# A change to a kernel

A Trainium2 kernel in raw Bass. Each change is traced through the code before it is run; then its result is given, and at the end why.

## The inputs

From the reference program:

~~~python
D_MODEL = 1024
BATCH = 1
SEQ = 512
DEPTH = 1
CHUNK = 64
Q_BLOCK = 128
MIX_WIDTH = D_MODEL
CONV_CH = MIX_WIDTH // 2
CONV_K = 31
N_HEADS = 8
V_HEAD_DIM = (MIX_WIDTH - CONV_CH) // N_HEADS
QK_NOPE_DIM = 64
QK_ROPE_DIM = 32
QK_HEAD_DIM = QK_NOPE_DIM + QK_ROPE_DIM
Q_LORA_RANK = D_MODEL // 4
KV_LORA_RANK = D_MODEL // 8
ROPE_THETA = 10000.0
IN_WIDTH = 2 * CONV_CH + Q_LORA_RANK + KV_LORA_RANK + QK_ROPE_DIM
N_GROUPS = 4
EXPERTS_PER_GROUP = 8
N_EXPERTS = N_GROUPS * EXPERTS_PER_GROUP
TOP_K = 2
D_EXPERT = D_MODEL // 4
EPS = 1e-6
DEPTH_2 = 2
HEAD_DIM = 64
SWA_Q_HEADS = 8
SWA_KV_HEADS = 2
SWA_G = SWA_Q_HEADS // SWA_KV_HEADS
DSA_Q_HEADS = 8
DSA_KV_HEADS = 1
DSA_G = DSA_Q_HEADS // DSA_KV_HEADS
IDX_HEADS = 8
IDX_DIM = 32
TOPK_MAX = 256
WINDOW = 128
BLOCK = 128
PLE_DIM = 256
MIX_WIDTH_2 = (SWA_Q_HEADS + DSA_Q_HEADS) * HEAD_DIM
D_FF = -(-(8 * D_MODEL) // (3 * 256)) * 256
DN_ALPHA = (2 * DEPTH_2) ** 0.25
DN_BETA = (8 * DEPTH_2) ** -0.25
NEG = -1e30
def setup_inputs(seed=0):
    out = dict(first_inputs(seed))
    for name, value in second_inputs(seed + 1).items():
        if name != "x":
            out[name + "_2"] = value
    return out
def setup_inputs(seed=0):
    import zlib
    import numpy as np
    out = dict(_drawn_inputs(seed))
    spreads = {}
    factors = {'b_ada': 4.89,
     'norm_mix': 8.0,
     'conv_b': 8.0,
     'conv_ln_g': 8.0,
     'conv_ln_b': 8.0,
     'q_a_norm': 8.0,
     'kv_a_norm': 8.0,
     'q_norm': 8.0,
     'k_norm': 8.0,
     'norm_ffn': 7.461,
     'b_group': 64.0,
     'b_expert': 8.0,
     'attn_sinks_2': 8.0,
     'idx_k_g_2': 64.0,
     'idx_k_b_2': 64.0}
    for name, (base, spread) in spreads.items():
        noise = np.random.default_rng([zlib.crc32(name.encode()), seed]).standard_normal(out[name].shape)
        drawn = base * np.exp(spread * noise) if base else spread * noise
        out[name] = __import__('jax').numpy.asarray(drawn.astype(out[name].dtype))
    for name, factor in factors.items():
        out[name] = (out[name] * factor).astype(out[name].dtype)
    return out
~~~

## The kernel

This version passes the check below. Parts that the changes do not touch are left out, as marked.

~~~python
from contextlib import ExitStack
import numpy as np
# ... lines 3 to 9 stand in the diff
S, D = 512, 1024
T, C8 = S // P, D // P
CONV, TAPS = 512, 31
# ... lines 13 to 16 left out
QR, KR = D // 4, D // 8
# ... lines 18 to 22 left out
FE = D // 4
# ... lines 24 to 26 left out
FF = 2816
FC = FF // P
PLE = 256
# ... lines 30 to 34 left out
SLOT = C8 * 2 * FE + 2 * D
XCOLS = 2 * S + P
ROUNDS = S // P
ARENA = 53200
# ... lines 39 to 44 stand in the diff
TURNED = [("qi", 0), ("qi", 1), ("ki", 0), ("ka", 0), ("ka", 1), ("qa", 0), ("qa", 1), ("qa", 2), ("qa", 3),
          ("kb", 0), ("qb", 0), ("qb", 1), ("qb", 2), ("qb", 3)]
UNITS = [(kind, t, h) for kind in "ab" for t in range(T) for h in range(8)]
TAKEN = -3e38
PICKS = KTOP // 8
class Banks:
    def __init__(self, before=None):
        self.before = before or [0] * 8
# ... lines 53 to 55 left out
    def take(self, key, bank=None, among=8):
        if bank is None:
            bank = self.next % among
            self.next = bank + 1
        self.where[key] = (bank, self.uses[bank])
        self.uses[bank] += 1
class Chain:
    def __init__(self, eng, sem):
        self.eng, self.sem, self.n = eng, sem, 0
# ... lines 65 to 67 left out
    def settle(self):
        self.eng.wait_ge(self.sem, self.n)
# ... lines 70 to 72 left out
    def restart(self):
        self.eng.sem_clear(self.sem)
# ... lines 75 to 91 left out
        for half in range(2):
# ... lines 93 to 112 left out
        for half in range(2):
# ... lines 114 to 124 left out
def plan_layer(before):
    b = Banks(before)
    for t in range(T):
        for half in range(2):
# ... lines 129 to 151 left out
    for t in range(T):
        for half in range(2):
            b.take(("mix", t, half))
        if t:
            for half in range(2):
                b.take(("x1T", t - 1, half))
# ... lines 158 to 160 left out
        for half in range(2):
            b.take(("pp", t, half))
    for half in range(2):
        b.take(("x1T", T - 1, half))
    for t in range(T):
        for half in range(2):
            b.take(("pg", t, half))
    for t in range(T):
# ... lines 169 to 178 stand in the diff
            if dt == BF16:
                ap = arena[:, off:off + n // 2].bitcast(BF16)
            elif dt == I32:
                ap = ap.bitcast(I32)
            if len(shape) == 2:
                return ap.rearrange("p (a b) -> p a b", a=shape[0])
            if len(shape) == 3:
                return ap.rearrange("p (a b c) -> p a b c", a=shape[0], b=shape[1])
            if len(shape) == 4:
                return ap.rearrange("p (a b c d) -> p a b c d", a=shape[0], b=shape[1], c=shape[2])
            return ap
        cursor = [0]
        def new(*shape, dt=F32):
            o = cursor[0]
            n = int(np.prod(shape))
            cursor[0] += (n + 1) // 2 if dt == BF16 else n
            cursor[0] += cursor[0] % 2
            return at(o, *shape, dt=dt)
        def sem(name):
            return ctx.enter_context(nc.semaphore(name))
        bank = [ctx.enter_context(nc.psum_tensor(f"bank{n}", [P, 512], F32)) for n in range(8)]
# ... lines 200 to 241 left out
        end_small, cursor[0] = cursor[0], first_small
# ... lines 243 to 255 left out
        lrs = new(T)
        assert cursor[0] <= end_small
# ... lines 258 to 263 stand in the diff
        base = cursor[0]
        rt0 = base
        ada_w = [at(base, C8, 512), at(base + 4096, C8, 512)]
        w_out = at(base, C8, D)
        off = base + 8192
# ... lines 269 to 303 left out
        H0 = cursor[0] - C8 * S - T * D
# ... lines 305 to 312 left out
        off = base + 4 * SLOT
# ... lines 314 to 351 left out
        dest = route(2, T, 2, dt=I32)
        slots_f = route(P)
        slots_i = route(P, dt=I32)
        idx_now = route(4, dt=I32)
        offB = base
        rest = IN2 - (IN2 - QI)
        w_in2 = [at(offB + C8 * rest, C8, IN2 - QI)]
        o = offB
# ... lines 360 to 362 left out
        assert FC * S <= C8 * rest
        o = offB
        turned = {}
        for key in TURNED[3:]:
            turned[key] = at(o, S)
            o += S
# ... lines 369 to 389 stand in the diff
            o += S
        IX = at(o, 3, S)
# ... lines 392 to 394 left out
        O2 = at(H0, 2, T, 512)
# ... lines 396 to 402 left out
        class Use:
# ... lines 404 to 412 left out
            def read(self, eng, key, i=0):
                n, u = self.b.where[key]
                eng.wait_ge(bank_full[n], self.b.before[n] + u + 1 + i * self.b.uses[n])
                return bank[n]
            def free(self, ins, key):
                ins.then_inc(bank_free[self.b.where[key][0]], 1)
            def evacuated(self, eng, key, i=0):
                n, u = self.b.where[key]
                eng.wait_ge(bank_free[n], self.b.before[n] + u + 1 + i * self.b.uses[n])
# ... lines 422 to 426 left out
        u2 = Use(b2)
        class Sig:
            def __init__(self, name, per):
                self.sem, self.per, self.n = sem(name), per, 0
            def inc(self, ins):
                ins.then_inc(self.sem, 1)
                self.n += 1
            def wait(self, eng, layer, k):
                eng.wait_ge(self.sem, layer * self.per + k)
# ... lines 436 to 443 left out
        s_apart = sem("apart")
# ... lines 445 to 508 left out
        d_pg = sem("w_pg_loaded")
        d_sm = sem("layer_small_loaded")
        d_ln1 = sem("ln1_loaded")
# ... lines 512 to 518 stand in the diff
        s_w1 = sem("second_rows_weighted")
        y_ix = Sig("index_scores_added", 3 * IXH)
        y_sel = Sig("selected", 3)
        y_neg = Sig("negated_max2", 64)
        y_pv = Sig("values_weighted2", 56)
        y_sinkd = Sig("sink_differences", T)
        y_sinke = Sig("sink_exponentials", T)
        y_mst = Sig("ln1_stats", T)
        y_mrs = Sig("ln1_rstd", T)
        y_x1 = Sig("ln1_done", T)
        y_ple = Sig("ple_done", 2 * T)
# ... lines 530 to 535 stand in the diff
        s_cmb = sem("combine_own")
        s_out = sem("out_stored")
        link_pe, link_dve, link_act, link_pool = sem("pe_own"), sem("dve_own"), sem("act_own"), sem("pool_own")
        slot_table = nc.dram_tensor("slot_table", (NE * S, 1), F32, kind="Internal").ap()
        sorted_rows = nc.dram_tensor("sorted_rows", (2 * S, D), F32, kind="Internal").ap()
        expert_rows = nc.dram_tensor("expert_rows", (2 * S, D), F32, kind="Internal").ap()
        block = ctx.enter_context(nc.Block())
        SMALL = 0
        def apart(eng):
            eng.sem_inc(s_apart, 1)
# ... lines 546 to 548 left out
        def weighted2(eng, n, l):
            kind, t, h = UNITS[n]
            if h == 7:
# ... lines 552 to 557 stand in the diff
            def load_ada(j):
                if j >= 2:
                    u1.evacuated(sp, ("ada", j - 2))
# ... lines 561 to 578 left out
            def load_expert(n, s, pre_use):
                sp.wait_ge(m_y, pre_use)
                for k, w in enumerate(("w_gate_e", "w_up_e")):
                    sp.dma_start(ring[s][:, :, k], i[w][0][bass.ds(n, 1)].rearrange("a (p c) n -> (a p) c n", c=C8)).then_inc(s_w[s], 16)
                sp.dma_start(ring_d[s], i["w_down_e"][0][bass.ds(n, 1)].rearrange("a (p c) n -> (a p) c n", c=2)).then_inc(s_w[s], 16)
# ... lines 584 to 610 left out
            with sp.Fori(0, LAYERS) as l:
                def of(name):
                    return i[name][bass.ds(l, 1)]
                def load_in(j):
                    a, b = IN_CUTS[j]
                    sp.dma_start(w_in2[j], of("w_in_2").rearrange("a (p c) n -> (a p) c n", c=C8)[:, :, a:b]).then_inc(d_in2[j], 16)
# ... lines 617 to 619 left out
                sp.dma_start(sinks, of("attn_sinks_2").rearrange("a n -> (a n)").partition_broadcast(P)).then_inc(d_sm, 16)
                sp.dma_start(ix_g, of("idx_k_g_2").rearrange("a n -> (a n)").partition_broadcast(P)).then_inc(d_sm, 16)
                sp.dma_start(ix_b, of("idx_k_b_2").rearrange("a n -> (a n)").partition_broadcast(P)).then_inc(d_sm, 16)
                sp.wait_ge(a_free, l + 1)
                apart(sp)
# ... lines 625 to 627 left out
                apart(sp)
                sp.dma_start(w_o2, of("w_o_2").rearrange("a (m p) n -> (a p) m n", p=P)).then_inc(d_o2, 16)
                u2.read(sp, ("s",) + UNITS[0], l)
                apart(sp)
                sp.dma_start(lnG, of("ln1_g_2").rearrange("a n -> (a n)").partition_broadcast(P)).then_inc(d_ln1, 16)
                sp.dma_start(lnB, of("ln1_b_2").rearrange("a n -> (a n)").partition_broadcast(P)).then_inc(d_ln1, 16)
                u2.read(sp, ("oT", 0), l)
                apart(sp)
                sp.dma_start(p_in, of("p_2").rearrange("l b (t p) n -> (l b p) t n", p=P)).then_inc(d_pp, 16)
                sp.dma_start(w_pp, of("w_pp_2").rearrange("a (c p) n -> (a p) c n", p=P)).then_inc(d_pp, 16)
                sp.dma_start(w_pg, of("w_pg_2").rearrange("a (p c) n -> (a p) c n", c=C8)).then_inc(d_pg, 16)
                u2.read(sp, ("mix", T - 1, 1), l)
# ... lines 640 to 646 stand in the diff
                y_x1.wait(sp, l, T)
                apart(sp)
                sp.dma_start(lnG, of("ln2_g_2").rearrange("a n -> (a n)").partition_broadcast(P)).then_inc(d_ln2, 16)
                sp.dma_start(lnB, of("ln2_b_2").rearrange("a n -> (a n)").partition_broadcast(P)).then_inc(d_ln2, 16)
# ... lines 651 to 659 stand in the diff
            sp.wait_ge(s_out, 16 * T)
        small = [
            (freqs, i["freqs"].partition_broadcast(P)),
# ... lines 663 to 676 left out
            (gate_a, i["b_ada"][0, 2 * D:3 * D].partition_broadcast(P)),
# ... lines 678 to 682 left out
        def _(pool):
            own = Chain(pool, link_pool)
            for k, (dst, src) in enumerate(small):
                pool.dma_start(dst, src, allow_slow_non_contiguous=True).then_inc(s_small, 16)
# ... lines 687 to 736 left out
            with pool.Fori(0, n_rounds) as r:
                with pool.Fori(0, NE // 4) as it:
                    own.restart()
                    for s in range(4):
                        n = r * NE + it * 4 + s
                        pool.wait_ge(m_st[s], SCATTERED + 16 * (r * (NE // 4) + it))
                        own.link(pool.tensor_copy(idx_now[:, s:s + 1], slots_i[:, bass.ds((it * 4 + s) * ROUNDS + r, 1)]))
                        pool.wait_ge(m_ya, n + 1 + CREDIT)
                        pool.wait_ge(m_yb, n + 1 + CREDIT)
# ... lines 746 to 756 left out
            with pool.Fori(0, LAYERS) as l:
                own.restart()
                y_kst.wait(pool, l, 1)
# ... lines 760 to 762 left out
                for t in range(T):
                    rstd_of(t, lambda: y_mst.wait(pool, l, t + 1), y_mrs.inc)
                for t in range(T):
                    rstd_of(t, lambda: y_est.wait(pool, l, t + 1), y_ers.inc)
        @block.scalar
        def _(act):
            own = Chain(act, link_act)
            act.wait_ge(s_c, 16)
            act.activation(c_silu, c_in, ACT.Silu).then_inc(s_silu, 1)
            act.wait_ge(s_x, 16 * T)
            for t in range(T):
                act.activation(HT[:, t * 2:t * 2 + 2], X[:, t], ACT.Square, accum_out=ss[:, t:t + 1]).then_inc(s_ss, 1)
# ... lines 775 to 840 left out
            for m in range(MC):
                act.wait_ge(s_cnorm, m + 1)
                act.activation(mixT[:, m], DW[:, m], ACT.Silu, bias=cln_b[:, m:m + 1], scale=cln_g[:, m:m + 1]).then_inc(s_yconv, 1)
# ... lines 844 to 859 left out
            act.sem_inc(m_silu, CREDIT)
            act.sem_inc(m_atc, CREDIT)
            act.sem_inc(m_yb, CREDIT)
            def silu(n, s):
                act.wait_ge(m_gu, n + 1 + CREDIT)
                act.wait_ge(m_a, n - 2 + 1 + CREDIT)
                act.activation(SG[:, s % 2], bank[s % 2][:, 0:FE], ACT.Silu).then_inc(m_silu, 1)
            def copy_at(n, s):
                act.wait_ge(m_at, n + 1 + CREDIT)
                act.wait_ge(m_y, n - 2 + 1 + CREDIT)
                act.copy(AT[:, s % 2], bank[2 + s % 2][:, 0:2 * P].rearrange("p (c m) -> p c m", c=2)).then_inc(m_atc, 1)
            def copy_y(n, it, s):
                act.wait_ge(m_y, n + 1 + CREDIT)
                act.wait_ge(m_st[s], SCATTERED + 16 * it)
                act.copy(Y[:, s, 512:], bank[5 + 2 * (s % 2)][:]).then_inc(m_yb, 1)
            act.wait_ge(s_rounds, 1)
            n_rounds = act.value_load(rounds[0:1, 0:1], min_val=1, max_val=ROUNDS)
            with act.Fori(0, n_rounds) as r:
                with act.Fori(0, NE // 4) as it:
                    n = r * NE + it * 4
                    for s in range(4):
                        silu(n + s, s)
                        if s:
                            copy_y(n + s - 1, r * (NE // 4) + it, s - 1)
                        copy_at(n + s, s)
                    copy_y(n + 3, r * (NE // 4) + it, 3)
            for t in range(T):
# ... lines 887 to 892 stand in the diff
                    a, b = IN_CUTS[j]
                    ps = u2.read(act, ("in", t, j), l)
                    u2.free(act.copy(PJ[:, t, a:b], ps[:, 0:b - a]), ("in", t, j))
                def take_turned(key, dst):
                    ps = u2.read(act, key, l)
                    u2.free(act.copy(dst, ps[:]), key)
                def take_tile(kind, t):
                    for half in range(2):
# ... lines 901 to 906 stand in the diff
                    take_in(t, 1)
                for key in TURNED[:3]:
                    take_turned(key, turned[key])
                n = 0
                for t in range(1, T):
                    for h in range(IXH):
                        if n >= 2:
                            y_ix.wait(act, l, n - 1)
# ... lines 915 to 922 left out
                def take_pt(n):
# ... lines 924 to 927 left out
                    ps = u2.read(act, ("pT", kind, t, h), l)
                    u2.free(act.copy(PT2[:, n % 3, 0:w], ps[:, 0:w]), ("pT", kind, t, h))
                for n, (kind, t, h) in enumerate(UNITS):
                    w = width(n)
                    kk = 0 if kind == "a" else 1
                    y_neg.wait(act, l, n + 1)
                    if n >= 3:
                        u2.evacuated(act, ("pT",) + UNITS[n - 3], l)
# ... lines 936 to 940 left out
                    if kind == "a" and h == 7:
                        y_sinkd.wait(act, l, t + 1)
                        y_sinke.inc(act.activation(es2[:, t], es2[:, t], ACT.Exp))
                for n in (len(UNITS) - 2, len(UNITS) - 1):
# ... lines 945 to 958 stand in the diff
                        if n >= 2:
                            y_ple.wait(act, l, n - 1)
                        ps = u2.read(act, ("pg", t, half), l)
                        u2.free(act.activation(SF[:, n % 2], ps[:], ACT.Sigmoid), ("pg", t, half))
# ... lines 963 to 974 stand in the diff
            dve.wait_ge(s_silu, 1)
            dve.tensor_copy(c_wide, c_silu.unsqueeze(2).broadcast_to([P, C8, P])).then_inc(s_cw, 1)
            dve.wait_ge(s_small, SMALL)
            own.link(dve.tensor_copy(pos, pos_i))
            def angles(cos, sin, blk, f0, n):
                for t in range(T):
                    own.mark(dve.tensor_scalar(sin[:, t], freqs[:, f0:f0 + n], pos[:, blk, t:t + 1], None, ALU.mult))
                own.settle()
                own.link(dve.tensor_scalar(cos, sin, 1 / (2 * np.pi), ROUND, ALU.mult, ALU.add))
                own.link(dve.tensor_scalar(cos, cos, -ROUND, None, ALU.add))
                for part in TWO_PI:
                    own.link(dve.scalar_tensor_tensor(sin, cos, -part, sin, ALU.mult, ALU.add))
# ... lines 987 to 989 left out
                own.mark(dve.tensor_scalar(cos, cos, float(np.pi / 2), None, ALU.add))
# ... lines 991 to 1081 left out
            def weighted(eng, n):
# ... lines 1083 to 1085 left out
                else:
                    eng.wait_ge(s_pv, t * (NH - 1) + h + 1)
# ... lines 1088 to 1097 left out
                u1.free(dve.tensor_copy(PT[:, n % 3, 0:(t + 1) * P], ps[:, 0:(t + 1) * P]), ("pT", t, h))
# ... lines 1099 to 1124 left out
            for t in range(T):
                if t:
                    dve.wait_ge(s_x1, t)
                for half in range(2):
                    cs = slice(512 * half, 512 * half + 512)
                    ps = u1.read(dve, ("mix", t, half))
                    u1.free(dve.tensor_tensor(xtmp[:, half], ps[:], gate_a[:, cs], ALU.mult), ("mix", t, half))
                for half in range(2):
                    cs = slice(512 * half, 512 * half + 512)
# ... lines 1134 to 1164 left out
            dve.tensor_tensor(gexp, GL, wide(ered[:, :, 0], NG), ALU.subtract).then_inc(s_gdiff, 1)
# ... lines 1166 to 1175 left out
            dve.tensor_tensor(ered[:, :, 4], ered[:, :, 2], ered[:, :, 1], ALU.subtract).then_inc(s_ediff, 1)
# ... lines 1177 to 1220 left out
            dve.sem_inc(m_a, CREDIT)
            dve.sem_inc(m_ya, CREDIT)
            dve.sem_inc(m_xw, CREDIT)
            u1.all_evacuated(dve, [("xsT", g, c) for g in range(2) for c in range(C8)])
            dve.wait_ge(s_pad, 1)
            def window(e, s):
                w0 = dve.value_load(win[0:1, bass.ds(e, 1)], min_val=0, max_val=2 * S)
                dve.tensor_copy(XW[s % 2], XsT[:, :, bass.ds(w0, P)]).then_inc(m_xw, 1)
            def product(n, s):
                dve.wait_ge(m_silu, n + 1 + CREDIT)
                dve.wait_ge(m_at, n - 2 + 1 + CREDIT)
                dve.tensor_tensor(A[:, s % 2], SG[:, s % 2], bank[s % 2][:, FE:], ALU.mult).then_inc(m_a, 1)
                window(n + 2, s)
            def copy_ya(n, it, s):
                dve.wait_ge(m_y, n + 1 + CREDIT)
                dve.wait_ge(m_st[s], SCATTERED + 16 * it)
                dve.tensor_copy(Y[:, s, 0:512], bank[4 + 2 * (s % 2)][:]).then_inc(m_ya, 1)
# ... lines 1238 to 1249 left out
            def stats(t):
                for half in range(2):
                    own.mark(dve.bn_stats(bst[:, t, half], X[:, t, 512 * half:512 * half + 512]))
                own.settle()
                return dve.bn_aggr(bag[:, t], bst[:, t])
            def normalise(t, gain, shift, rstd_ready):
                own.link(dve.scalar_tensor_tensor(X[:, t], X[:, t], bag[:, t, 0:1], gain, ALU.subtract, ALU.mult))
                rstd_ready()
                return dve.scalar_tensor_tensor(X[:, t], X[:, t], lrs[:, t:t + 1], shift, ALU.mult, ALU.add)
            for t in range(T):
# ... lines 1260 to 1264 left out
                stats(t).then_inc(s_mean, 1)
                dve.wait_ge(s_mean, t + 1)
# ... lines 1267 to 1272 stand in the diff
                dve.wait_ge(d_sm, 48 * (l + 1))
                own.mark(dve.tensor_scalar(nsinks, sinks, -1.0, None, ALU.mult))
                own.settle()
                def rotate(src, dst, cos, sin, heads, half, copies=1):
# ... lines 1277 to 1281 left out
                    own.settle()
                    for n in range(copies):
                        for k, op, lo in ((0, ALU.subtract, 0), (2, ALU.add, half)):
                            ins = dve.tensor_tensor(dst[n][:, :, :, lo:lo + half], r[k], r[k + 1], op)
                            if n < copies - 1 or lo == 0:
                                own.mark(ins)
                    y_rot.inc(ins)
                    own.settle()
# ... lines 1290 to 1303 left out
                y_kst.wait(dve, l, 1)
# ... lines 1305 to 1307 left out
                y_rot.wait(dve, l, 1)
                y_krs.wait(dve, l, 1)
# ... lines 1310 to 1316 left out
                for t in range(1, T):
                    w = (t + 1) * P
                    for h in range(IXH):
# ... lines 1320 to 1323 left out
                        else:
                            y_ix.wait(dve, l, n)
# ... lines 1326 to 1328 left out
                    y_ix.wait(dve, l, n)
# ... lines 1330 to 1342 left out
                y_rot.wait(dve, l, 2)
                rotate(heads_of(KA, 2, HD), [KD[:, :, :, n] for n in range(2)], c32, s32, 2, 32, copies=2)
                y_rot.wait(dve, l, 3)
# ... lines 1346 to 1350 left out
                y_rot.wait(dve, l, 4)
                rotate(heads_of(KB, 1, HD), [KBD[:, :, n:n + 1] for n in range(2)], c32, s32, 1, 32, copies=2)
                y_rot.wait(dve, l, 5)
                qb = heads_of(QB, 8, HD)
                rotate(qb, [qb], c32, s32, 8, 32)
                def row_max(n):
# ... lines 1357 to 1366 left out
                    if kind == "a" and h == 7:
                        y_neg.wait(dve, l, n + 1)
                        y_sinkd.inc(dve.tensor_tensor(es2[:, t], nmx2[:, 0, t], sinks, ALU.add))
                def take_o(kind, t):
                    kk = 0 if kind == "a" else 1
                    u2.evacuated(dve, ("s", kind, t, 7), l)
                    if kind == "a":
                        y_sinke.wait(dve, l, t + 1)
# ... lines 1375 to 1379 left out
                for n in range(len(UNITS) + 3):
                    if n < len(UNITS):
                        row_max(n)
                    if n < PICKS:
                        pick(2 * PICKS + n)
# ... lines 1385 to 1390 stand in the diff
                        cs = slice(512 * half, 512 * half + 512)
                        ps = u2.read(dve, ("mix", t, half), l)
                        u2.free(dve.scalar_tensor_tensor(X[:, t, cs], X[:, t, cs], ALPHA, ps[:], ALU.mult, ALU.add), ("mix", t, half))
                    u2.all_evacuated(dve, [("mix", t, half) for half in range(2)], l)
# ... lines 1395 to 1400 stand in the diff
                        u2.evacuated(dve, ("pg", t, half), l)
                        cs = slice(512 * half, 512 * half + 512)
                        y_ple.inc(dve.tensor_tensor(PLB[:, t, cs], PLB[:, t, cs], SF[:, n % 2], ALU.mult))
                        n += 1
# ... lines 1405 to 1417 stand in the diff
                for t in range(T):
                    for half in range(2):
                        cs = slice(512 * half, 512 * half + 512)
                        ps = u2.read(dve, ("dn", t, half), l)
                        u2.free(dve.tensor_tensor(X[:, t, cs], X[:, t, cs], ps[:], ALU.add), ("dn", t, half))
                    u2.all_evacuated(dve, [("dn", t, half) for half in range(2)], l)
                    y_est.inc(stats(t))
                    y_est.wait(dve, l, t + 1)
                    normalise(t, lnG, lnB, lambda: y_ers.wait(dve, l, t + 1)).then_inc(layer_in, 1)
        @block.tensor
        def _(pe):
# ... lines 1429 to 1481 left out
            for t in range(T):
                ts = slice(t * P, (t + 1) * P)
# ... lines 1484 to 1579 left out
            for x in (m_gu, m_at, m_y):
                pe.sem_inc(x, CREDIT)
# ... lines 1582 to 1584 left out
            def gate_up(n, it, s):
                pe.wait_ge(m_xw, n + 1 + CREDIT)
                pe.wait_ge(s_w[s], 48 * (it + 1))
                pe.wait_ge(m_a, n - 2 + 1 + CREDIT)
# ... lines 1589 to 1591 left out
            def turn_a(n, s):
                pe.wait_ge(m_a, n + 1 + CREDIT)
                pe.wait_ge(m_atc, n - 2 + 1 + CREDIT)
# ... lines 1595 to 1597 left out
            def down(n, s):
                pe.wait_ge(m_atc, n + 1 + CREDIT)
                pe.wait_ge(m_ya, n - 2 + 1 + CREDIT)
                pe.wait_ge(m_yb, n - 2 + 1 + CREDIT)
# ... lines 1602 to 1617 left out
            pe.wait_ge(m_y, n_rounds * NE + CREDIT)
            pe.sem_inc(b_free, 1)
            pe.sem_inc(a_free, 1)
            pe.sem_inc(f_g, CREDIT)
            with pe.Fori(0, LAYERS) as l:
# ... lines 1623 to 1649 left out
                def turn_heads(keys):
                    for kind, j in keys:
                        order, piece = source[kind]
                        y_rot.wait(pe, l, order)
# ... lines 1654 to 1668 left out
                def scores(n):
# ... lines 1670 to 1674 left out
                    if kind == "b" and t and h == 0:
                        y_sel.wait(pe, l, t)
# ... lines 1677 to 1717 left out
                for t in range(T):
                    for half in range(2):
                        ps = u2.begin(pe, ("mix", t, half), l)
                        for m in range(C8):
                            ins = pe.matmul(ps[:], HT[:, m, t * P:(t + 1) * P], w_o2[:, m, 512 * half:512 * half + 512], start=m == 0, stop=m == C8 - 1)
                        u2.full(ins, ("mix", t, half))
                    if t:
                        y_x1.wait(pe, l, t)
                        tile("x1T", t - 1)
                pe.wait_ge(d_pp, 32 * (l + 1))
                for c in range(2):
                    turn2(("plT", c), [p_in[:, t, c * P:(c + 1) * P] for t in range(T)])
                u2.all_evacuated(pe, [("plT", c) for c in range(2)], l)
                for t in range(T):
                    for half in range(2):
                        ps = u2.begin(pe, ("pp", t, half), l)
                        for c in range(2):
                            ins = pe.matmul(ps[:], pT[:, c, t * P:(t + 1) * P], w_pp[:, c, 512 * half:512 * half + 512], start=c == 0, stop=c == 1)
# ... lines 1736 to 1770 stand in the diff
                        y_dn.inc(ins)
_OUTS = [((1, 512, 1024), "float32")]
def kernel(**inputs):
# ... lines 1774 to 1776 left out
    arrays = {k: np.ascontiguousarray(v) for k, v in inputs.items()}
    arrays["freqs"] = np.concatenate([THETA ** (-np.arange(n) / n) for n in (16, 32)]).astype(np.float32)
    ins = {k: nc.dram_tensor(k, a.shape, mybir.dt.from_np(a.dtype), kind="ExternalInput").ap() for k, a in arrays.items()}
    out = nc.dram_tensor("y", (1, S, D), F32, kind="ExternalOutput").ap()
    build(nc, ins, out)
    return run_bass_kernel_spmd(nc, [arrays], core_ids=[0]).results[0]["y"]
~~~

## The check

Each version is built for the chip and then run in the instruction-level simulator with its race detector on. The run must end, and the outputs must be finite and agree with the reference within bounds. A version can fail by a data race, a semaphore race, a deadlock, NaN or inf, wrong values, a read of memory that it has not written, or a refusal by the build. The simulator fills memory that was never written with NaN and refuses most reads of bytes that still belong to an earlier tile.

## Change 1, to the kernel above

~~~diff
--- before.py
+++ after.py
@@ -3,7 +3,7 @@
 import concourse.bass as bass
 from concourse import mybir
 P = 128
-F32, BF16, I32 = mybir.dt.float32, mybir.dt.bfloat16, mybir.dt.int32
+F32, F32R, BF16, I32 = mybir.dt.float32, mybir.dt.float32r, mybir.dt.bfloat16, mybir.dt.int32
 ALU = mybir.AluOpType
 ACT = mybir.ActivationFunctionType
 AX = mybir.AxisListType.X
@@ -39,6 +39,7 @@
 CREDIT = 4
 THETA = 10000.0
 TWO_PI = [6.28125, 0.0019350051879882812, 3.0199159819567e-07]
+DN_SLOTS = 6
 ROUND = 12582912.0
 QA, KA, VA, QB, KB, VB, QI, KI, WI = 0, 512, 640, 768, 1280, 1344, 1408, 1664, 1696
 IN_CUTS = [(QI, IN2), (QA, KA), (KA, QB), (QB, KB), (KB, QI)]
@@ -169,10 +170,24 @@
         for half in range(2):
             b.take(("dn", t, half), bank=2 * t + half)
     return b
+def split_product(pe, ps, x, w, start, stop):
+    xh, xl = x
+    wh, wl = w
+    pe.matmul(ps, xh, wh, start=start, stop=False)
+    pe.matmul(ps, xh, wl, start=False, stop=False)
+    return pe.matmul(ps, xl, wh, start=False, stop=stop)
 def build(nc, i, out, stop=None):
     ctx = ExitStack()
     with ctx:
         arena = ctx.enter_context(nc.sbuf_tensor("arena", [P, ARENA], F32))
+        origin = nc.sbuf_base - 4 * ARENA
+        def part(name, off, *shape, dt=F32R):
+            ap = nc.alloc_sbuf_tensor_at(name, [P, int(np.prod(shape))], dt, offset=origin + 4 * off)[:]
+            if len(shape) == 2:
+                return ap.rearrange("p (a b) -> p a b", a=shape[0])
+            if len(shape) == 3:
+                return ap.rearrange("p (a b c) -> p a b c", a=shape[0], b=shape[1])
+            return ap
         def at(off, *shape, dt=F32):
             n = int(np.prod(shape))
             ap = arena[:, off:off + n]
@@ -258,6 +273,7 @@
         cursor[0] = end_small
         gate_a = new(D)
         gate_f = new(D)
+        cursor[0] += -cursor[0] % 8
         X = new(T, D)
         H = new(T, D)
         HT = new(C8, S)
@@ -369,21 +385,34 @@
         Pr2 = at(o, 3, S)
         PT2 = at(o + 3 * S, 3, S)
         assert o + 6 * S <= offB + C8 * rest
+        pg_hi = part("w_pg_hi", offB, C8, D)
+        p_in = at(offB + C8 * D, T, PLE)
+        w_pp = at(offB + C8 * D + T * PLE, 2, D)
+        assert C8 * D + T * PLE + 2 * D <= C8 * rest
+        pT = at(offB + C8 * rest, 2, S)
         aT = at(offB, FC, S)
+        aT_whole = part("product_whole", offB, FC, S, dt=F32)
+        gu_lo = [part("gate_up_lo0", offB + C8 * rest, 2, C8, P), part("gate_up_lo1", H0, 2, C8, P)]
+        HT_hi = part("ht_hi", H0 + T * D, C8, S)
+        a_hi = [part(f"product_hi{n}", H0 + 2 * D + n * S, S) for n in range(2)]
+        a_lo = [part(f"product_lo{n}", H0 + 3 * D + n * S, S) for n in range(2)]
         o = offB + C8 * IN2
         w_o2 = at(o, C8, D)
+        gu_hi = [part(f"gate_up_hi{n}", o + 4 * D + n * 2 * D, 2, C8, P) for n in range(2)]
+        dn_hi1, dn_lo1 = part("down_hi1", o + 4 * D, D), part("down_lo1", o + 5 * D, D)
         lnin_g = at(o, D)
         lnin_b = at(o + D, D)
-        gu = [at(o + n * 2 * D, 2, C8, P) for n in range(2)]
+        gu = [part(f"gate_up_whole{n}", o + n * 2 * D, 2, C8, P, dt=F32) for n in range(2)]
         o += C8 * D
         PJ = at(o, T, IN2)
-        p_in = at(o, T, PLE)
-        pT = at(o + T * PLE, 2, S)
-        w_pp = at(o + T * PLE + 2 * S, 2, D)
-        SF = at(o + T * PLE + 2 * S + 2 * D, 2, S)
+        HT_lo = part("ht_lo", o, C8, S)
+        SF = at(o + C8 * S, 2, S)
         o += T * IN2
-        w_pg = at(o, C8, D)
-        w_dn = at(o, 8, D)
+        w_pg = part("w_pg_whole", o, C8, D, dt=F32)
+        pg_lo = part("w_pg_lo", o, C8, D)
+        w_dn = part("down_whole", o, DN_SLOTS, D, dt=F32)
+        dn_hi = [part("down_hi0", o + DN_SLOTS * D, D), dn_hi1]
+        dn_lo = [part("down_lo0", o + (DN_SLOTS + 1) * D, D), dn_lo1]
         assert o + C8 * D <= ARENA, o + C8 * D
         for key in TURNED[:3]:
             turned[key] = at(o, S)
@@ -512,7 +541,7 @@
         d_ln2 = sem("ln2_loaded")
         d_pp = sem("ple_loaded")
         d_gu = [sem("gate_up_loaded0"), sem("gate_up_loaded1")]
-        d_dn = [sem(f"w_down_loaded{n}") for n in range(8)]
+        d_dn = [sem(f"w_down_loaded{n}") for n in range(DN_SLOTS)]
         y_kst = Sig("key_stats", 1)
         y_krs = Sig("key_rstd", 1)
         y_rot = Sig("rotated", 6)
@@ -530,6 +559,13 @@
         y_est = Sig("ln2_stats", T)
         y_ers = Sig("ln2_rstd", T)
         y_dn = Sig("down_chunk_used", FC - 1)
+        y_xhi = Sig("x1_high_parts", 2 * T)
+        y_ghi = Sig("w_pg_high_parts", C8)
+        y_glo = Sig("w_pg_low_parts", C8)
+        y_dhi = Sig("down_high_parts", FC)
+        y_dlo = Sig("down_low_parts", FC)
+        f_hi = sem("ff_high_parts")
+        f_lo = sem("ff_low_parts")
         f_g = sem("ff_gate_up_done")
         f_s = sem("ff_silu_done")
         f_a = sem("ff_product_done")
@@ -552,6 +588,9 @@
                 u2.read(eng, ("o", kind, t), l)
             else:
                 y_pv.wait(eng, l, n - n // 8 + 1)
+        def down_loaded(eng, f, l):
+            per = (FC - 1 - f % DN_SLOTS) // DN_SLOTS + 1
+            eng.wait_ge(d_dn[f % DN_SLOTS], 16 * per * l + 16 * (f // DN_SLOTS + 1))
         @block.sync
         def _(sp):
             sp.dma_start(c_in, i["c"].rearrange("b (p c) -> (b p) c", c=C8)).then_inc(s_c, 16)
@@ -640,7 +679,7 @@
                 apart(sp)
                 with sp.Fori(0, FC // 2) as it:
                     for s in range(2):
-                        sp.wait_ge(f_g, l * FC + it * 2 + s - 2 + 1 + CREDIT)
+                        sp.wait_ge(f_lo, l * FC + it * 2 + s - 2 + 1 + CREDIT)
                         for k in range(2):
                             sp.dma_start(gu[s][:, k], of("w_gu_2").rearrange("a (p c) (k f n) -> k f (a p) c n", c=C8, k=2, n=P)
                                          [k, bass.ds(it * 2 + s, 1)].rearrange("f p c n -> (f p) c n")).then_inc(d_gu[s], 16)
@@ -651,9 +690,10 @@
                 u2.read(sp, ("pg", T - 1, 1), l)
                 apart(sp)
                 for f in range(FC):
-                    if f >= 8:
-                        y_dn.wait(sp, l, f - 8 + 1)
-                    sp.dma_start(w_dn[:, f % 8], of("w_down_2").rearrange("a (f p) n -> f (a p) n", p=P)[f]).then_inc(d_dn[f % 8], 16)
+                    if f >= DN_SLOTS:
+                        y_dlo.wait(sp, l, f - DN_SLOTS + 1)
+                        apart(sp)
+                    sp.dma_start(w_dn[:, f % DN_SLOTS], of("w_down_2").rearrange("a (f p) n -> f (a p) n", p=P)[f]).then_inc(d_dn[f % DN_SLOTS], 16)
             for t in range(T):
                 sp.wait_ge(layer_in, LAYERS * T + t + 1)
                 sp.dma_start(out[0, t * P:(t + 1) * P], X[:, t]).then_inc(s_out, 16)
@@ -887,6 +927,7 @@
                 act.wait_ge(s_yin[t], 16)
                 act.activation(Yin[:, t, 1], Yin[:, t, 1], ACT.Copy, scale=wts[:, t, 1:2]).then_inc(s_w1, 1)
             act.sem_inc(f_s, CREDIT)
+            act.sem_inc(f_hi, CREDIT)
             with act.Fori(0, LAYERS) as l:
                 own.restart()
                 def take_in(t, j):
@@ -901,6 +942,27 @@
                         ps = u2.read(act, (kind, t, half), l)
                         u2.free(act.copy(HT[:, 4 * half:4 * half + 4, t * P:(t + 1) * P], ps[:].rearrange("p (c m) -> p c m", c=4)),
                                 (kind, t, half))
+                def split_x1(t):
+                    for half in range(2):
+                        ps = u2.read(act, ("x1T", t, half), l)
+                        y_xhi.inc(act.copy(HT_hi[:, 4 * half:4 * half + 4, t * P:(t + 1) * P], ps[:].rearrange("p (c m) -> p c m", c=4)))
+                def gate_up_high(it, s):
+                    n = l * FC + it * 2 + s
+                    act.wait_ge(d_gu[s], 32 * (l * (FC // 2) + it + 1))
+                    act.wait_ge(f_g, n - 2 + 1 + CREDIT)
+                    act.copy(gu_hi[s], gu[s]).then_inc(f_hi, 1)
+                def ff_silu(it, s):
+                    n = l * FC + it * 2 + s
+                    act.wait_ge(f_g, n + 1 + CREDIT)
+                    act.wait_ge(f_a, n - 2 + 1 + CREDIT)
+                    act.activation(SF[:, s], bank[2 * s][:], ACT.Silu).then_inc(f_s, 1)
+                def down_high(f):
+                    down_loaded(act, f, l)
+                    if f >= 2:
+                        y_dn.wait(act, l, f - 2 + 1)
+                    act.copy(dn_hi[f % 2], w_dn[:, f % DN_SLOTS])
+                    act.wait_ge(f_a, l * FC + f + 1 + CREDIT)
+                    y_dhi.inc(act.copy(a_hi[f % 2], aT_whole[:, f]))
                 for t in range(T):
                     take_tile("xT", t)
                     take_in(t, 0)
@@ -945,14 +1007,20 @@
                     take_pt(n)
                 for j in range(C8):
                     take_turned(("oT", j), HT[:, j])
-                for t in range(T - 1):
-                    take_tile("x1T", t)
+                split_x1(0)
+                act.wait_ge(d_pg, 16 * (l + 1))
+                apart(act)
+                for c in range(C8):
+                    y_ghi.inc(act.copy(pg_hi[:, c], w_pg[:, c]))
+                for t in range(1, T - 1):
+                    split_x1(t)
                 for c in range(2):
                     take_turned(("plT", c), pT[:, c])
                 for t in range(T):
                     for half in range(2):
                         take_turned(("pp", t, half), PLB[:, t, 512 * half:512 * half + 512])
-                take_tile("x1T", T - 1)
+                split_x1(T - 1)
+                gate_up_high(0, 0)
                 n = 0
                 for t in range(T):
                     for half in range(2):
@@ -963,12 +1031,18 @@
                         n += 1
                 y_ple.wait(act, l, n)
                 apart(act)
-                with act.Fori(0, FC // 2) as it:
-                    for s in range(2):
-                        n = l * FC + it * 2 + s
-                        act.wait_ge(f_g, n + 1 + CREDIT)
-                        act.wait_ge(f_a, n - 2 + 1 + CREDIT)
-                        act.activation(SF[:, s], bank[2 * s][:], ACT.Silu).then_inc(f_s, 1)
+                with act.Fori(0, FC // 2 - 1) as it:
+                    gate_up_high(it, 1)
+                    ff_silu(it, 0)
+                    gate_up_high(it + 1, 0)
+                    ff_silu(it, 1)
+                gate_up_high(FC // 2 - 1, 1)
+                ff_silu(FC // 2 - 1, 0)
+                for f in range(2):
+                    down_high(f)
+                ff_silu(FC // 2 - 1, 1)
+                for f in range(2, FC):
+                    down_high(f)
         @block.vector
         def _(dve):
             own = Chain(dve, link_dve)
@@ -1267,6 +1341,7 @@
                 dve.wait_ge(s_lnin, 32)
                 normalise(t, lnin_g, lnin_b, lambda: dve.wait_ge(s_lnr, t + 1)).then_inc(layer_in, 1)
             dve.sem_inc(f_a, CREDIT)
+            dve.sem_inc(f_lo, CREDIT)
             own.settle()
             with dve.Fori(0, LAYERS) as l:
                 own.restart()
@@ -1385,6 +1460,25 @@
                     if n >= 4 and (n - 3) % 8 == 0:
                         take_o(*UNITS[n - 4][:2])
                 take_o("b", T - 1)
+                def split_x1(t):
+                    for half in range(2):
+                        ps = u2.read(dve, ("x1T", t, half), l)
+                        y_xhi.wait(dve, l, 2 * t + half + 1)
+                        place = (slice(None), slice(4 * half, 4 * half + 4), slice(t * P, (t + 1) * P))
+                        u2.free(dve.tensor_tensor(HT_lo[place], ps[:].rearrange("p (c m) -> p c m", c=4), HT_hi[place].bitcast(F32), ALU.subtract),
+                                ("x1T", t, half))
+                def gate_up_low(it, s):
+                    dve.wait_ge(f_hi, l * FC + it * 2 + s + 1 + CREDIT)
+                    dve.tensor_tensor(gu_lo[s], gu[s], gu_hi[s].bitcast(F32), ALU.subtract).then_inc(f_lo, 1)
+                def ff_product(it, s):
+                    n = l * FC + it * 2 + s
+                    dve.wait_ge(f_s, n + 1 + CREDIT)
+                    dst = aT[:, bass.ds(it * 2 + s, 1)].rearrange("p a n -> p (a n)")
+                    dve.tensor_tensor(dst, SF[:, s], bank[2 * s + 1][:], ALU.mult).then_inc(f_a, 1)
+                def down_low(f):
+                    y_dhi.wait(dve, l, f + 1)
+                    dve.tensor_tensor(dn_lo[f % 2], w_dn[:, f % DN_SLOTS], dn_hi[f % 2].bitcast(F32), ALU.subtract)
+                    y_dlo.inc(dve.tensor_tensor(a_lo[f % 2], aT_whole[:, f], a_hi[f % 2].bitcast(F32), ALU.subtract))
                 dve.wait_ge(d_ln1, 32 * (l + 1))
                 for t in range(T):
                     for half in range(2):
@@ -1395,6 +1489,14 @@
                     y_mst.inc(stats(t))
                     y_mst.wait(dve, l, t + 1)
                     y_x1.inc(normalise(t, lnG, lnB, lambda: y_mrs.wait(dve, l, t + 1)))
+                    if t:
+                        split_x1(t - 1)
+                    if t == T - 2:
+                        for c in range(C8):
+                            y_ghi.wait(dve, l, c + 1)
+                            y_glo.inc(dve.tensor_tensor(pg_lo[:, c], w_pg[:, c], pg_hi[:, c].bitcast(F32), ALU.subtract))
+                split_x1(T - 1)
+                gate_up_low(0, 0)
                 n = 0
                 for t in range(T):
                     for half in range(2):
@@ -1405,13 +1507,20 @@
                 y_ple.wait(dve, l, n)
                 for t in range(T):
                     own.mark(dve.scalar_tensor_tensor(X[:, t], X[:, t], ALPHA, PLB[:, t], ALU.mult, ALU.add))
-                with dve.Fori(0, FC // 2) as it:
-                    for s in range(2):
-                        n = l * FC + it * 2 + s
-                        dve.wait_ge(f_s, n + 1 + CREDIT)
-                        dve.tensor_tensor(aT[:, bass.ds(it * 2 + s, 1)].rearrange("p a n -> p (a n)"), SF[:, s], bank[2 * s + 1][:],
-                                          ALU.mult).then_inc(f_a, 1)
-                u2.read(dve, ("dn", T - 1, 1), l)
+                own.settle()
+                with dve.Fori(0, FC // 2 - 1) as it:
+                    gate_up_low(it, 1)
+                    ff_product(it, 0)
+                    gate_up_low(it + 1, 0)
+                    ff_product(it, 1)
+                gate_up_low(FC // 2 - 1, 1)
+                ff_product(FC // 2 - 1, 0)
+                for f in range(2):
+                    down_low(f)
+                ff_product(FC // 2 - 1, 1)
+                for f in range(2, FC):
+                    down_low(f)
+                y_dlo.wait(dve, l, FC)
                 dve.sem_inc(a_free, 1)
                 own.settle()
                 dve.wait_ge(d_ln2, 32 * (l + 1))
@@ -1736,35 +1845,39 @@
                         u2.full(ins, ("pp", t, half))
                 y_x1.wait(pe, l, T)
                 tile("x1T", T - 1)
-                pe.wait_ge(d_pg, 16 * (l + 1))
+                y_glo.wait(pe, l, C8)
                 u2.all_evacuated(pe, [("x1T", t, half) for t in range(T) for half in range(2)], l)
                 for t in range(T):
                     for half in range(2):
                         ps = u2.begin(pe, ("pg", t, half), l)
                         for c in range(C8):
-                            ins = pe.matmul(ps[:], HT[:, c, t * P:(t + 1) * P], w_pg[:, c, 512 * half:512 * half + 512], start=c == 0, stop=c == C8 - 1)
+                            ts, cs = slice(t * P, (t + 1) * P), slice(512 * half, 512 * half + 512)
+                            ins = split_product(pe, ps[:], (HT_hi[:, c, ts], HT_lo[:, c, ts]), (pg_hi[:, c, cs], pg_lo[:, c, cs]),
+                                                c == 0, c == C8 - 1)
                         u2.full(ins, ("pg", t, half))
                 u2.all_evacuated(pe, [("pg", t, half) for t in range(T) for half in range(2)], l)
                 apart(pe)
                 with pe.Fori(0, FC // 2) as it:
                     for s in range(2):
                         n = l * FC + it * 2 + s
-                        pe.wait_ge(d_gu[s], 32 * (l * (FC // 2) + it + 1))
+                        pe.wait_ge(f_lo, n + 1 + CREDIT)
                         pe.wait_ge(f_a, n - 2 + 1 + CREDIT)
                         for k in range(2):
                             for c in range(C8):
-                                ins = pe.matmul(bank[2 * s + k][:], gu[s][:, k, c], HT[:, c], start=c == 0, stop=c == C8 - 1)
+                                ins = split_product(pe, bank[2 * s + k][:], (gu_hi[s][:, k, c], gu_lo[s][:, k, c]),
+                                                    (HT_hi[:, c], HT_lo[:, c]), c == 0, c == C8 - 1)
                         ins.then_inc(f_g, 1)
                 pe.wait_ge(f_a, l * FC + FC + CREDIT)
                 pe.sem_inc(b_free, 1)
                 for f in range(FC):
-                    pe.wait_ge(d_dn[f % 8], 16 * ((FC - 1 - f % 8) // 8 + 1) * l + 16 * (f // 8 + 1))
+                    y_dlo.wait(pe, l, f + 1)
                     for t in range(T):
                         for half in range(2):
                             key = ("dn", t, half)
                             ps = u2.begin(pe, key, l) if f == 0 else bank[b2.where[key][0]]
-                            ins = pe.matmul(ps[:], aT[:, f, t * P:(t + 1) * P], w_dn[:, f % 8, 512 * half:512 * half + 512],
-                                            start=f == 0, stop=f == FC - 1)
+                            ts, cs = slice(t * P, (t + 1) * P), slice(512 * half, 512 * half + 512)
+                            ins = split_product(pe, ps[:], (a_hi[f % 2][:, ts], a_lo[f % 2][:, ts]), (dn_hi[f % 2][:, cs], dn_lo[f % 2][:, cs]),
+                                                f == 0, f == FC - 1)
                             if f == FC - 1:
                                 u2.full(ins, key)
                     if f < FC - 1:
~~~

### Trace

1. Hunks in order.
   - F32R, `DN_SLOTS = 6`, `split_product` and `part` are added; the cursor is aligned to 8 floats before `X`.
   - `w_pg`, `gu`, `w_dn` and `aT` get high and low halves. `p_in`, `w_pp` and `pT` move.
   - `d_dn` shrinks to 6. Five Sigs plus `f_hi` and `f_lo` are added, and `down_loaded`.
   - SP gates `gu` on `f_lo` and `w_dn` on `y_dlo`.
   - ACT gets high copies and DVE gets low subtracts; `a_free` now follows `y_dlo`.
   - PE runs three products per chunk.

2. Addresses. QI = 1408, so `rest` = 1408 and C8*rest = 11264 floats. WI + 8 gives IN2 = 1704 and C8*IN2 = 13632. From offB:
   - pg_hi 0–8192, p_in 8192–9216, w_pp 9216–11264, pT 11264–12288, gu_lo0 11264–13312, aT 0–11264
   - gu whole 13632–17728; gu_hi0 17728–19776, gu_hi1 19776–21824
   - dn_hi1 17728–18752, dn_lo1 18752–19776
   - HT_lo 21824–25920, SF 25920–26944, inside PJ (ends 28640)
   - w_pg/pg_lo 28640–36832; w_dn 28640–34784; dn_hi0 and dn_lo0 fill 34784–36832

   The top address keeps the old assert and grows by at most 7 floats of alignment. ARENA*4 = 212800 is a multiple of 32, so `origin` is the arena start if `sbuf_base` is its end.

3. Do `p_in` and `w_pp` land on live data? They load after `u2.read(sp, ("oT", 0), l)`. PT2 and Pr2 are in this region, and PE reads them in the value products and transposes before the oT group. MATMULs complete in program order by the Trainium skill's TensorE page, so that wait covers them. `pg_hi` is written after ACT read x1T 0, later still.

4. x1T banks now have two readers. ACT copies and does `y_xhi.inc`. DVE waits `2 * t + half + 1`, subtracts, and alone frees the bank. One free per use remains, and the two reads never overlap. HT_hi block t-1 is written after mix t, whose operand columns for that block are finished.

5. Can the x1 stretch deadlock?
   - PE runs mix0, mix1, x1T0, mix2, x1T1, mix3, x1T2, plT, pp, x1T3.
   - DVE at t=1 does split 0 after `y_x1` 2; ACT supplies high 0 as its first step. ACT then waits `d_pg`, a DMA issued before the mix wait, and copies eight chunks.
   - DVE at t=2 waits high 1, then `y_ghi` 1..8, which ACT gives before split 1.
   - Within this run the bank reuse spacing leaves pp two banks behind x1T2, freed by DVE at t=3.
   - `y_glo` reaches 8 at t=2. No cycle is found.

6. `pg_lo[:, c]` overwrites `w_pg[:, c]`. DVE waits `y_ghi` c+1 after ACT's read, and each element is read and written at the same place. PE waits `y_glo` 8, and the old `d_pg` wait is carried by ACT.

7. Gate/up, n=0: SP waits `f_lo` >= 3, met by DVE's credit of 4. ACT waits `d_gu[0]` 32, copies, `f_hi` = 5. DVE waits 5, `f_lo` = 5; PE waits 5. gu_lo0 covers pT, but DVE has already read x1T3, which PE issues after pp. Middle, n=10: ACT waits `f_g` >= 13, so product 8 is done before gu_hi0 changes; DVE's gu_lo0 write waits the resulting `f_hi` and inherits this. SP refills gu[0] only after `f_lo` for n=8. Layer 1, n=22: ACT waits `f_g` >= 25, while layer 0 left 26.

8. gu_lo1 is at H0. Its first write is `gate_up_low(0, 1)`, after the new `own.settle()` that closes the `X`, `PLB` instructions. PLB's address is in a left-out line; if it is the H area, the settle closes its reads.

9. Does the interleaved loop cross-wait? ACT: high 1, silu 0, high 2, silu 1. High 2 needs `f_g` for 0; silu 1 needs PE n=1, which needs low 1. DVE gives low 1 before product 0. PE n=2 needs low 2 and product 0. The last trip peels to n=20 and 21 with each index once. SF slot n waits product n-2, and PE waits it too.

10. Down, early f. ACT passes silu of n=20 (`f_g` for 20), then writes dn_hi1 over gu_hi0, which PE no longer reads. Product 21 may still read gu_hi1 at 19776 and gu_lo1 at H0–H0+2048; dn_lo1 ends at 19776 and a_hi starts at H0+2048. No overlap. ACT's high 0 and 1 need the `d_dn` loads and `f_a` 1 and 2. High 2 needs `y_dn` 1, after PE f=0, which needs all 22 products; silu 21 precedes it on ACT and product 21 precedes low 2 on DVE.

11. The uncounted `dn_hi` copy and `dn_lo` subtract are covered by the next instruction's increment? The printed `rotate` publishes several writes by the last one's `y_rot`, and ACT/DVE queues are strict FIFO by the skill's PSUM page. The low half's same-engine read of aT is closed through `f_a`, ACT and `y_dhi`.

12. w_dn counts: slot 0 takes f = 0,6,12,18, and (21-0)//6+1 = 4. Slot 4 takes 4,10,16, and (21-4)//6+1 = 3. Slot refill waits `y_dlo` f-5, after both readers. At f=21 ACT waits `y_dn` 20, within the per-layer 21.

13. `a_free` now rises before PE finishes f=21, which reads dn_hi1 and dn_lo1 in w_o2's area and a_hi/a_lo in H. Input weights after it cover 0–11264, where only aT lived, and aT's readers ended at `y_dlo` 22. Does w_o2 follow at once? Lines 625–627 are left out. In layer 0 `a_free` comes from PE, while DVE later reads lnin_g in that same area, so `a_free` alone could not protect w_o2 in the passing code; an `apart(sp)` also stands before the load, as it does after most of the printed waits in SP's layer loop. This points to a wait there, not seen.

14. `b_free` follows `f_a` of all products, so gu_lo0 is dead before w_in2[0] reloads over it.

15. Operands: PE gets F32R pairs written by ACT or DVE as F32R; subtract inputs are bitcast to F32; PSUM has one input per DVE operation. Each group starts once and stops once. High×high plus both cross terms keeps the error small.

16. Forecast: the riskiest access is the w_o2 reload against PE's last read of dn_hi1, closed by the inferred wait in the left-out lines. The printed chains close the rest, so a pass is expected, with builder treatment of overlapping F32R tensors as remaining risk.

Verdict before the run: it passes the check (chance of passing: 80 in 100).

### Result

The version read memory that it had not written, or went out of bounds.

~~~text
RuntimeError: Attempt to read data for sbuf tensor product_whole_50 (id: 8) accessed memory that's potentially conflicting with
  - arena (line 182, 
~~~

## Trying a fix

The message, cut after "line 182", refuses a read through `product_whole` because its bytes may belong to `arena`, the tensor allocated at that line. Change 1 names one range, offB to offB + FC*S, twice: `aT = at(...)` is a view of `arena`, while `aT_whole = part("product_whole", ...)` is a separate tensor. `ff_product` writes through `aT`; after `f_a`, `down_high(0)` reads `aT_whole[:, 0]`, and `down_low` reads the same tensor. The semaphores order this, but nothing ever wrote `product_whole`. The repair must put writer and readers on one tensor. Changing the single writer suffices and leaves both readers as intended. The other printed whole tensors, `gu`, `w_pg` and `w_dn`, are loaded and read under one name, and the high and low halves likewise.

~~~diff
--- before.py
+++ after.py
@@ -1474,5 +1474,5 @@
                     n = l * FC + it * 2 + s
                     dve.wait_ge(f_s, n + 1 + CREDIT)
-                    dst = aT[:, bass.ds(it * 2 + s, 1)].rearrange("p a n -> p (a n)")
+                    dst = aT_whole[:, bass.ds(it * 2 + s, 1)].rearrange("p a n -> p (a n)")
                     dve.tensor_tensor(dst, SF[:, s], bank[2 * s + 1][:], ALU.mult).then_inc(f_a, 1)
                 def down_low(f):
~~~

Each of the 22 products is now written to `product_whole` before ACT and DVE read it there, so the bytes belong to the tensor that reads them. Address, shape, dtype and every semaphore count stay as they were, and the next layer's input weights take the bytes back by writing first. The remaining risk is a fault hidden behind this one: the down stage had not run, and the `w_o2` reload after the earlier `a_free` rests on left-out lines. Chance of passing: 80 in 100.

The patched version was refused by the build.

~~~text
DOES NOT COMPILE: (TensorTensor: I-5358)Source Kernel "kernel:"File "kernel.py",line 1477 [INTERNAL_ERROR] [NCC_IBIR228] State buffer allocation failed: total size of tensors that need to be allocated in state buffer to execute I-5358 exceeds state buffer per-partition capacity.
Total accessed bytes per partition: 257864
Tensor details:
arena: 212800 Bytes per Partition and total of: 27238400 Bytes in SB
product_whole_50: 45056 Bytes per Partition and total of: 5767168 Bytes in SB
SB partition size: 229376
[cut]
~~~

### A second try, on top of the first

The first try named the right fault but mended the wrong end; the build refused it, so no run followed. `ff_product` also reads `SF`, a view of `arena`. The verifier charges an instruction the full size of every tensor that it names: 212800 bytes for `arena` plus 45056 for `product_whole` (FC*S floats) makes 257856, and the message totals 257864 against 229376. The writer must therefore stay on `arena`, and the two readers must move there. The copy to `a_hi` then names `arena` and one 2048-byte tensor, 214848 bytes; the subtract names `arena`, `a_hi` and `a_lo`, 216896 bytes. Both fit. `product_whole` then has no user, so its allocation goes. Loading `SF` into a separate tensor would change more lines.

~~~diff
--- before.py
+++ after.py
@@ -392,5 +392,4 @@
         pT = at(offB + C8 * rest, 2, S)
         aT = at(offB, FC, S)
-        aT_whole = part("product_whole", offB, FC, S, dt=F32)
         gu_lo = [part("gate_up_lo0", offB + C8 * rest, 2, C8, P), part("gate_up_lo1", H0, 2, C8, P)]
         HT_hi = part("ht_hi", H0 + T * D, C8, S)
@@ -963,5 +962,5 @@
                     act.copy(dn_hi[f % 2], w_dn[:, f % DN_SLOTS])
                     act.wait_ge(f_a, l * FC + f + 1 + CREDIT)
-                    y_dhi.inc(act.copy(a_hi[f % 2], aT_whole[:, f]))
+                    y_dhi.inc(act.copy(a_hi[f % 2], aT[:, f]))
                 for t in range(T):
                     take_tile("xT", t)
@@ -1474,10 +1473,10 @@
                     n = l * FC + it * 2 + s
                     dve.wait_ge(f_s, n + 1 + CREDIT)
-                    dst = aT_whole[:, bass.ds(it * 2 + s, 1)].rearrange("p a n -> p (a n)")
+                    dst = aT[:, bass.ds(it * 2 + s, 1)].rearrange("p a n -> p (a n)")
                     dve.tensor_tensor(dst, SF[:, s], bank[2 * s + 1][:], ALU.mult).then_inc(f_a, 1)
                 def down_low(f):
                     y_dhi.wait(dve, l, f + 1)
                     dve.tensor_tensor(dn_lo[f % 2], w_dn[:, f % DN_SLOTS], dn_hi[f % 2].bitcast(F32), ALU.subtract)
-                    y_dlo.inc(dve.tensor_tensor(a_lo[f % 2], aT_whole[:, f], a_hi[f % 2].bitcast(F32), ALU.subtract))
+                    y_dlo.inc(dve.tensor_tensor(a_lo[f % 2], aT[:, f], a_hi[f % 2].bitcast(F32), ALU.subtract))
                 dve.wait_ge(d_ln1, 32 * (l + 1))
                 for t in range(T):
~~~

Writer and both readers now use `aT`, so the products are read through the tensor that wrote them. The write is again the instruction that already built, and the two reads stay below 229376 bytes with more than 12000 to spare. Addresses, values and semaphore counts do not change. What remains is the down stage and the second layer, not yet run, above all the `w_o2` reload after the earlier `a_free`, whose wait likely stands in a left-out line. Chance of passing: 80 in 100.

The patched version passed the check.

The pass confirms that reading through `aT` ends the refusal and fits the build; the patched version was not run on a chip. It gives up only the unused name `product_whole`. Addresses, values and waits are unchanged, so the patch only quiets the name check. The first try's "Changing the single writer suffices" is false: the build refused it. The second try's claim that a separate tensor for `SF` would change more lines is not borne out, so its "The writer must therefore stay on `arena`" is too strong: `SF` is made in one line, and every printed use writes and reads it by that name. That variant was not built. The `w_o2` wait in left-out lines was a guess.

## Why change 1 failed

The message and the stated check give the deciding rule: bytes written through one tensor are, for most reads, refused when they are read through another, even at equal addresses and in order. The old kernel was safe because it wrote and read `aT` through `arena`.

On a chip this fault should do no harm (not run). An operand is a start address with steps and counts, as the Trainium skill's SBUF page describes it, and `f_a` orders each product before its read under either name.

The trace in hindsight. Step 2 listed "aT 0–11264" and never listed `aT_whole` as a second tensor there. Step 11 then wrote "The low half's same-engine read of aT is closed through `f_a`, ACT and `y_dhi`", although the read names `aT_whole`. It proved the order and never asked which tensor had written the bytes. Setting `dst = aT[...]` beside `aT_whole[:, f]` would have shown the refusal.

Step 16 kept "overlapping F32R tensors" as a builder risk. The tensor is F32, and the simulator, not the builder, refused the read, so the risk was too vague and misplaced.

Step 11 also drew completion of the uncounted `dn_hi` and `dn_lo` writes from strict FIFO and from the printed `rotate`. A precedent in the code is not a rule, so the printed `rotate` does not prove it. The patched version keeps those lines; only its simulator pass is known.

To carry over. When a change adds a second tensor over bytes of an existing one, match each read to a write made through that same tensor; equal addresses and a correct semaphore chain do not satisfy this simulator's ownership check. Before choosing which name to keep, add up the full sizes of all tensors that each instruction would name.
